# A change to a kernel

A Trainium2 kernel in Tile. Each change is traced through the code before it is run; then its result is given, and at the end why.

## The inputs

From the reference program:

~~~python
D_MODEL = 2048
BATCH = 1
SEQ = 256
DEPTH = 1
N_MEM = 256
HEAD_DIM = 128
N_ATTN_HEADS = 8
ATTN_WIDTH = N_ATTN_HEADS * HEAD_DIM
CONV_CH = D_MODEL // 2
MIX_WIDTH = ATTN_WIDTH + CONV_CH
IN_WIDTH = 3 * ATTN_WIDTH + 2 * CONV_CH
CONV_K = 31
MOBA_BLOCK = 256
MOBA_TOPK = 3
Q_CHUNK = 64
N_BUCKETS = 32
MAX_DISTANCE = 2048
N_CROSS_HEADS = 4
CROSS_HEAD_DIM = 128
CROSS_WIDTH = N_CROSS_HEADS * CROSS_HEAD_DIM
D_FF = 4 * D_MODEL
EPS = 1e-6
kernel_name = "hybrid_moba_conformer_xattn_block"
_drawn_inputs = setup_inputs
def setup_inputs(seed: int = 0) -> dict:
    key = jax.random.key(seed)
    ks = jax.random.split(key, 24)
    f32 = jnp.float32
    nrm = lambda k, shape, s: jax.random.normal(k, shape, f32) * s
    gain = lambda k, shape: 1.0 + 0.02 * jax.random.normal(k, shape, f32)
    L = DEPTH
    return {
        "x": jax.random.normal(ks[0], (BATCH, SEQ, D_MODEL), f32),
        "mem": jax.random.normal(ks[1], (BATCH, N_MEM, D_MODEL), f32),
        "g_mix": gain(ks[2], (L, D_MODEL)),
        "w_in": nrm(ks[3], (L, D_MODEL, IN_WIDTH), D_MODEL ** -0.5),
        "conv_w": nrm(ks[4], (L, CONV_K, CONV_CH), CONV_K ** -0.5),
        "conv_b": nrm(ks[5], (L, CONV_CH), 0.02),
        "conv_ln_g": gain(ks[6], (L, CONV_CH)),
        "conv_ln_b": nrm(ks[7], (L, CONV_CH), 0.02),
        "w_out": nrm(ks[8], (L, MIX_WIDTH, D_MODEL), MIX_WIDTH ** -0.5),
        "rel_bias": nrm(ks[9], (N_BUCKETS, N_ATTN_HEADS), 0.5),
        "g_cross": gain(ks[10], (L, D_MODEL)),
        "g_mem": gain(ks[11], (L, D_MODEL)),
        "wq_c": nrm(ks[12], (L, D_MODEL, CROSS_WIDTH), D_MODEL ** -0.5),
        "wk_c": nrm(ks[13], (L, D_MODEL, CROSS_WIDTH), D_MODEL ** -0.5),
        "wv_c": nrm(ks[14], (L, D_MODEL, CROSS_WIDTH), D_MODEL ** -0.5),
        "wo_c": nrm(ks[15], (L, CROSS_WIDTH, D_MODEL), CROSS_WIDTH ** -0.5),
        "g_mlp": gain(ks[16], (L, D_MODEL)),
        "w1": nrm(ks[17], (L, D_MODEL, D_FF), D_MODEL ** -0.5),
        "w2": nrm(ks[18], (L, D_FF, D_MODEL), D_FF ** -0.5),
        "g_final": gain(ks[19], (D_MODEL,)),
    }
def setup_inputs(seed=0):
    import zlib
    import numpy as np
    out = dict(_drawn_inputs(seed))
    spreads = {}
    factors = {'g_mix': 5.311,
     'conv_b': 3.026,
     'conv_ln_g': 5.439,
     'conv_ln_b': 6.724,
     'g_cross': 8.0,
     'g_mem': 8.0,
     'g_mlp': 10.147,
     'g_final': 8.443}
    for name, (base, spread) in spreads.items():
        noise = np.random.default_rng([zlib.crc32(name.encode()), seed]).standard_normal(out[name].shape)
        drawn = base * np.exp(spread * noise) if base else spread * noise
        out[name] = __import__('jax').numpy.asarray(drawn.astype(out[name].dtype))
    for name, factor in factors.items():
        out[name] = (out[name] * factor).astype(out[name].dtype)
    return out
~~~

## The kernel

This version passes the check below.

~~~python
import math
from contextlib import ExitStack
import concourse.bass as bass
import concourse.tile as tile
from concourse import mybir
from concourse.masks import make_identity
from concourse._compat import with_exitstack
F32 = mybir.dt.float32
F32R = mybir.dt.float32r
AF = mybir.ActivationFunctionType
OP = mybir.AluOpType
AX = mybir.AxisListType
P = 128
T = 256
D = 2048
KT = D // P
CONV_CH = 1024
CONV_K = 31
N_HEADS = 8
N_CROSS = 4
N_BUCKETS = 32
MAX_DISTANCE = 2048
EPS = 1e-6
SCALE = 128 ** -0.5
MASK = -1.0e30
U0, V0, QK0, MK0, MV0, WOUT0, WQ0, WO0, MLP0, NSTEP = 0, 16, 24, 40, 44, 48, 64, 68, 72, 200
G_MIX, G_CROSS, G_MEM, G_MLP, CB, LG, LB, CW = 0, 16, 32, 48, 64, 72, 80, 88
NPAR = CW + 8 * CONV_K
RAW_BUFS = 4
SPLIT_BUFS = 3
AHEAD = 2
WOUT_ORDER = [(0, 0), (1, 0), (2, 0), (0, 1), (1, 1), (2, 1), (3, 0), (3, 1)]
STEP_US = 5.25
PARTED = {2: (3, 7, 11), 6: (24, 28, 32), 24: (3, 7, 11), 50: (3, 7, 11), 77: (24, 28, 32),
          104: (3, 7, 11), 136: (3, 7, 11), 168: (3, 7, 11)}
WARM = 14
ROOM = 128
ACT_SHIFT = (0, 0, 96, 96)
S_SHIFT = {"a0": 32, "a1": 32, "c0": 96, "c1": 96}
MIX_STEP = 16
def bucket(d):
    half = N_BUCKETS // 2
    if d < half:
        return d
    b = half + int(math.log(d / half) / math.log(MAX_DISTANCE / half) * (N_BUCKETS - half))
    return min(b, N_BUCKETS - 1)
class Metered:
    def __init__(self, eng):
        self.eng, self.at = eng, 0.0
    def __getattr__(self, name):
        op = getattr(self.eng, name)
        def issue(out, *args, **kw):
            self.at += 0.12 + 1.05e-3 * out.free_size()
            return op(out, *args, **kw)
        return issue
class Bank:
    def __init__(self, ap):
        self.ap = ap
        self.begun = False
@with_exitstack
def tile_hybrid_block(ctx: ExitStack, tc: tile.TileContext, xT, memT, w, par, rel, gfin, out):
    nc = tc.nc
    act, dve, pool, pe = nc.scalar, Metered(nc.vector), nc.gpsimd, nc.tensor
    ctx.enter_context(tc.manual_schedule())
    sb = ctx.enter_context(tc.tile_pool(name="sb", bufs=1))
    ps = ctx.enter_context(tc.tile_pool(name="ps", bufs=1, space=bass.MemoryType.PSUM))
    dr = ctx.enter_context(tc.tile_pool(name="dr", bufs=1, space=bass.MemoryType.DRAM))
    count = [0]
    def nm(s):
        count[0] += 1
        return f"{s}_{count[0]}"
    def ring(shape=(P, 512)):
        return sb.tile(list(shape), F32, tag="ring", name=nm("ring"), bufs=7)
    def small():
        return sb.tile([P, 16], F32, tag="small", name=nm("small"), bufs=4)
    def bank(tag):
        return Bank(ps.tile([P, 512], F32, tag=tag, name=nm(tag), bufs={"mm": 4, "cv": 2, "sm": 2}[tag]))
    def mm(bk, o, lhsT, rhs, stop):
        pe.matmul(o, lhsT=lhsT, rhs=rhs, start=not bk.begun, stop=stop, skip_group_check=True)
        bk.begun = True
    def mm3(bk, o, a, b, stop):
        mm(bk, o, a[0], b[0], False)
        mm(bk, o, a[0], b[1], False)
        mm(bk, o, a[1], b[0], stop)
    ident = sb.tile([P, P], F32, name="ident")
    ones = sb.tile([P, P], F32, name="ones")
    part = sb.tile([P, NPAR], F32, name="part")
    rr = sb.tile([P, 16], F32, name="rr")
    def col(base, i):
        return part[:, base + i:base + i + 1]
    hT = [sb.tile([P, 4, T], F32, tag=f"hT{g}", name=f"hT{g}") for g in range(4)]
    raw, wh, wl = {}, {}, {}
    def load(j):
        if j < NSTEP:
            raw[j] = sb.tile([P, 2048], F32, tag="raw", name=f"raw{j}", bufs=RAW_BUFS)
            if j:
                nc.sync.dma_start(raw[j], w[j])
    nc.sync.dma_start(part[:, 0:CB], par[:, 0:CB])
    load(0)
    for i in range(4):
        act.dma_start(hT[0][:, i, :], xT[:, i, :])
        nc.sync.dma_start(raw[0][:, i * 512:(i + 1) * 512], w[0, :, i * 512:(i + 1) * 512])
    for g in range(1, 4):
        nc.sync.dma_start(hT[g], xT[:, 4 * g:4 * g + 4, :])
        load(g)
    nc.sync.dma_start(part[:, CB:], par[:, CB:])
    relt = sb.tile([8, N_BUCKETS], F32, name="relt")
    nc.sync.dma_start(relt, rel)
    pool.memset(ones, 1.0)
    make_identity(nc, ident)
    act.activation(rr[:, 14:15], ones[:, 0:1], AF.Copy)
    warm = bank("sm")
    for i in range(WARM):
        pe.transpose(warm.ap[:, (i % 4) * P:(i % 4 + 1) * P], ones, ident)
    hooks = {}
    def at(place, j, fn, frac=0):
        hooks.setdefault((place, j), []).append((frac, fn))
    def run_hooks(place, j):
        for _, fn in hooks.pop((place, j), []):
            fn()
    def split_tiles(j):
        first = MIX_STEP if V0 <= j < QK0 or MV0 <= j < WOUT0 else 0
        for x, d in (("wh", wh), ("wl", wl)):
            d[j] = sb.tile([P, 2048 + ROOM], F32R, tag=x, name=f"{x}{j}", bufs=SPLIT_BUFS)[:, first:first + 2048]
    def split_high(j):
        if j < NSTEP:
            split_tiles(j)
            act.activation(wh[j], raw[j], AF.Copy)
    def on_pool(j):
        return 8 <= j < WOUT0 and j % 7 == 4
    def split_low(j):
        if j < NSTEP:
            if on_pool(j):
                for i in range(4):
                    s = slice(i * 512, (i + 1) * 512)
                    pool.tensor_sub(wl[j][:, s], raw[j][:, s], wh[j].bitcast(F32)[:, s])
            else:
                dve.tensor_sub(wl[j], raw[j], wh[j].bitcast(F32))
    act_tiles = {}
    def shifted(tag, shift, name=None):
        t = sb.tile([P, 8 * T + ROOM], F32R, tag=tag, name=nm(name or tag))
        return tuple(t[:, shift + i * 4 * T:shift + (i + 1) * 4 * T].rearrange("p (a b) -> p a b", a=4)
                     for i in range(2))
    def new_act(g):
        act_tiles[g] = shifted(f"act{g}", (ACT_SHIFT[g] + MIX_STEP) % ROOM)
    def split_act(g, src, gain, i):
        hi, lo = act_tiles[g]
        c = col(gain, 4 * g + i)
        act.activation(hi[:, i, :], src[:, i, :], AF.Copy, scale=c)
        dve.scalar_tensor_tensor(lo[:, i, :], src[:, i, :], c, hi.bitcast(F32)[:, i, :],
                                 op0=OP.mult, op1=OP.subtract)
    def split_act_group(g, src, gain):
        new_act(g)
        for i in range(4):
            split_act(g, src, gain, i)
    def act_pair(kt):
        hi, lo = act_tiles[kt // 4]
        return hi[:, kt % 4, :], lo[:, kt % 4, :]
    class Stats:
        def __init__(self, n, eps):
            self.n, self.eps, self.acc = n, eps, None
        def add(self, src, eng):
            if self.acc is None:
                self.acc = sb.tile([P, 2, T], F32, tag="acc512", name=nm("acc512"))
                act.activation(self.acc, src, AF.Square)
            else:
                sq = ring((P, 2, T))
                act.activation(sq, src, AF.Square)
                eng.tensor_tensor(self.acc, self.acc, sq, op=OP.add)
        def group(self, src, eng):
            self.add(src[:, 0:2, :], eng)
            self.add(src[:, 2:4, :], eng)
        def fold(self):
            dve.tensor_tensor(self.acc[:, 0, :], self.acc[:, 0, :], self.acc[:, 1, :], op=OP.add)
        def totals(self):
            bk = bank("sm")
            for t in range(2):
                mm(bk, bk.ap[:, t:t + 1], self.acc[:, 0, t * P:(t + 1) * P], ones[:, 0:1], True)
            self.tot = bk.ap
        def chain(self, r):
            rsqrt(self.tot[:, 0:2], r, 2, self.n, self.eps)
    def rsqrt(tot, r, k, n, eps):
        s = small()
        v, y, a = s[:, 0:k], s[:, k:2 * k], s[:, 2 * k:3 * k]
        dve.tensor_scalar(v, tot, 1.0 / n, eps, op0=OP.mult, op1=OP.add)
        act.activation(y, v, AF.Sqrt)
        dve.reciprocal(y, y)
        dve.tensor_tensor(a, v, y, op=OP.mult)
        dve.tensor_tensor(a, a, y, op=OP.mult)
        dve.tensor_scalar(a, a, -0.5, 1.5, op0=OP.mult, op1=OP.add)
        dve.tensor_tensor(r, y, a, op=OP.mult)
    def spread(r):
        bk = bank("sm")
        for t in range(2):
            pe.transpose(bk.ap[:, t * P:(t + 1) * P], r[:, t:t + 1].to_broadcast([P, P]), ident)
        rb = sb.tile([P, T], F32, tag="Rb", name=nm("Rb"), bufs=2)
        act.copy(rb, bk.ap[:, :T])
        return rb
    def twice(rb):
        return rb.unsqueeze(1).to_broadcast([P, 2, T])
    def pair(ap):
        return ap.rearrange("p (a b) -> p a b", a=2)
    r_x, r_m, r_ln, r_1, r_2, rs_1 = (rr[:, 2 * i:2 * i + 2] for i in range(6))
    dram_rev = dr.tile([8, P * 383], F32, name="dram_rev")
    bias = sb.tile([P, 8, T], F32, tag="acc0", name="bias")
    def make_bias():
        rev = sb.tile([P, 2, T + CONV_K - 1], F32, tag="hp", name="rev", bufs=4)
        rev = rev.rearrange("p a b -> p (a b)")[0:8, 0:512]
        pool.memset(rev[:, 0:384], MASK)
        d = 0
        while d < T:
            e = d
            while e + 1 < T and bucket(e + 1) == bucket(d):
                e += 1
            b = bucket(d)
            pool.tensor_copy(rev[:, 255 - e:256 - d], relt[:, b:b + 1].to_broadcast([8, e - d + 1]))
            d = e + 1
        return rev
    def spread_bias():
        act.dma_start(dram_rev.rearrange("h (p j) -> h p j", p=P),
                      rev[:, 0:383].unsqueeze(1).to_broadcast([8, P, 383]))
    def load_bias():
        nc.sync.dma_start(bias, bass.AP(tensor=dram_rev.tensor, offset=dram_rev.offset + 127,
                                        ap=[[382, P], [P * 383, 8], [1, T]]))
    pe_units = {}
    def weight_stationary(j, banks, kg, acts, kts=4, cols=512, last=None):
        units = []
        nf = cols // P
        for i in range(kts):
            def unit(i=i):
                for m in range(nf):
                    s = slice(i * cols + m * P, i * cols + (m + 1) * P)
                    bk = banks[m // 2]
                    o = bk.ap[:, (m % 2) * T:(m % 2 + 1) * T]
                    hi, lo = acts(kg * 4 + i)
                    h, l = wh[j][:, s], wl[j][:, s]
                    for n, (a, b) in enumerate(((h, hi), (h, lo), (l, hi))):
                        stop = last and i == kts - 1 and n == 2
                        if 3 * (nf * i + m) + n in PARTED.get(j, ()):
                            mm(bk, o[:, 0:64], a, b[:, 0:64], False)
                            mm(bk, o[:, 64:], a, b[:, 64:], stop)
                        else:
                            mm(bk, o, a, b, stop)
            units.append(unit)
        return units
    def act_stationary(j, banks, kg, acts, last, ts=(0, 1), kts=4):
        units = []
        for i in range(kts):
            def unit(i=i):
                hi, lo = acts(kg * 4 + i)
                for t in ts:
                    s = slice(t * P, (t + 1) * P)
                    c = slice(i * 512, (i + 1) * 512)
                    mm3(banks[t], banks[t].ap, (hi[:, s], lo[:, s]), (wh[j][:, c], wl[j][:, c]),
                        last and i == kts - 1)
            units.append(unit)
        return units
    def block(j0, n, kind, acts, evac, place="pre", lag=0, tag="mm"):
        banks = []
        def open_banks():
            banks.extend([bank(tag), bank(tag)])
        for k in range(n):
            def make(k=k):
                if k == 0:
                    open_banks()
                return kind(j0 + k, banks, k, acts, last=(k == n - 1))
            pe_units[j0 + k] = make
        at(place, j0 + n + lag, lambda: evac(banks))
    st_x = Stats(D, EPS)
    RB = {}
    def split_both(j, g):
        new_act(g)
        split_tiles(j)
        for i in range(4):
            s = slice(i * 512, (i + 1) * 512)
            split_act(g, hT[g], G_MIX, i)
            act.activation(wh[j][:, s], raw[j][:, s], AF.Copy)
            dve.tensor_sub(wl[j][:, s], raw[j][:, s], wh[j].bitcast(F32)[:, s])
    split_both(0, 0)
    split_both(1, 1)
    for g in range(4):
        at("late", 2 + g // 2, lambda g=g: st_x.group(hT[g], dve))
    at("late", 4, st_x.fold)
    at("mid", 5, st_x.totals, 3)
    at("mid", 5, lambda: st_x.chain(r_x), 3)
    def spread_x():
        RB["x"] = spread(r_x)
        RB["qk"] = sb.tile([P, 2, T], F32, name="RbS")
        act.activation(RB["qk"][:, 0, :], RB["x"], AF.Copy, scale=SCALE)
        act.copy(RB["qk"][:, 1, :], RB["x"])
    at("mid", 6, spread_x, 1)
    background = []
    hp = {}
    csum = [None]
    def conv_ops(i):
        cv = [None]
        def begin():
            cv[0] = [bank("cv").ap[:, 0:T], bank("cv").ap[:, 0:T]]
        def tap(c, j):
            if c == 0 and j == 0:
                begin()
            src = hp[i][:, c, j:j + T]
            wc = col(CW, (2 * i + c) * CONV_K + j)
            if j == 0:
                dve.tensor_scalar(cv[0][c], src, wc, None, op0=OP.mult)
            else:
                dve.scalar_tensor_tensor(cv[0][c], src, wc, cv[0][c], op0=OP.mult, op1=OP.add)
        def evac():
            for c in range(2):
                act.activation(hp[i][:, c, CONV_K - 1:], cv[0][c], AF.Identity, bias=col(CB, 2 * i + c))
            done = hp[i][:, :, CONV_K - 1:]
            if i == 1:
                csum[0] = sb.tile([P, 2, T], F32, tag="acc512", name="csum")
                pool.tensor_add(csum[0], hp[0][:, :, CONV_K - 1:], done)
            elif i > 1:
                pool.tensor_add(csum[0], csum[0], done)
            return True
        for j in range(CONV_K):
            for c in range(2):
                background.append(lambda c=c, j=j: tap(c, j))
        background.append(evac)
    def evac_u(i, banks):
        hp[i] = sb.tile([P, 2, T + CONV_K - 1], F32, tag="hp", name=f"hp{i}", bufs=4)
        pool.memset(hp[i][:, :, 0:CONV_K - 1], 0.0)
        for c in range(2):
            t = ring((P, 2, T))
            dve.tensor_tensor(t, pair(banks[c].ap), twice(RB["x"]), op=OP.mult)
            act.activation(t[:, 1, :], t[:, 1, :], AF.Sigmoid)
            pool.tensor_mul(hp[i][:, c, CONV_K - 1:], t[:, 0, :], t[:, 1, :])
        conv_ops(i)
    for i in range(4):
        block(U0 + 4 * i, 4, weight_stationary, act_pair, lambda b, i=i: evac_u(i, b), lag=3 if i == 0 else 0)
    memraw = []
    st_m = Stats(D, EPS)
    MIX = ["a0", "a1", "c0", "c1"]
    def load_mem():
        for g in range(4):
            if g % 2 == 0:
                both = sb.tile([P, 8 * T + ROOM], F32, tag=f"mix{MIX[2 + g // 2]}", name=f"mem{g}")
            t = both[:, (g % 2) * 4 * T:(g % 2 + 1) * 4 * T].rearrange("p (a b) -> p a b", a=4)
            nc.sync.dma_start(t, memT[:, 4 * g:4 * g + 4, :])
            memraw.append(t)
    rev = make_bias()
    at("early", 8, spread_bias)
    at("early", 20, load_bias)
    at("early", 5, load_mem)
    for g in range(4):
        at("pre", 8 + g, lambda g=g: st_m.group(memraw[g], pool))
    at("late", 13, st_m.fold)
    at("mid", 15, st_m.totals, 2)
    at("mid", 15, lambda: st_m.chain(r_m), 2)
    def spread_m():
        RB["m"] = spread(r_m)
    at("mid", 16, spread_m, 2)
    for g in range(4):
        at("pre", (38, 39, 40, 42)[g], lambda g=g: split_act_group(g, memraw[g], G_MEM))
    vv = [None]
    def evac_v(b, banks):
        if b == 0:
            vv[0] = sb.tile([P, 2, 1024], F32, tag="acc1", name="vv")
        for t in range(2):
            act.activation(vv[0][:, t, b * 512:(b + 1) * 512], banks[t].ap, AF.Copy, scale=r_x[:, t:t + 1])
    for b in range(2):
        block(V0 + 4 * b, 4, act_stationary, act_pair, lambda bk, b=b: evac_v(b, bk))
    mix = {}
    def mix_tiles(key):
        if key not in mix:
            mix[key] = shifted(f"mix{key}", (S_SHIFT[key] + MIX_STEP) % ROOM)
        return mix[key]
    def evac_split(dst, i, src):
        hi, lo = dst
        act.activation(hi[:, i, :], src, AF.Copy)
        dve.tensor_sub(lo[:, i, :], src, hi.bitcast(F32)[:, i, :])
    def self_attention(b):
        st = {}
        s0 = QK0 + 4 * b + 4
        heads = (2 * b, 2 * b + 1)
        def evac_qk(banks):
            for h, bk in zip(heads, banks):
                st["qk", h] = ring((P, 2, T))
                dve.tensor_tensor(st["qk", h], pair(bk.ap), RB["qk"], op=OP.mult)
        def scores():
            for h in heads:
                bk = bank("sm")
                q, k = st["qk", h][:, 0, :], st["qk", h][:, 1, :]
                mm(bk, bk.ap[:, 0:P], q[:, 0:P], k[:, 0:P], True)
                mm(bk, bk.ap[:, P:3 * P], q[:, P:T], k, True)
                st["s", h] = bk.ap
        def softmax_a():
            for h in heads:
                pr, s = ring(), small()
                st["p", h], st["z", h] = pr, s
                for t, (lo, hi), bs in ((0, (0, P), bias[:, h, P:T]), (1, (P, 3 * P), bias[:, h, :])):
                    dve.tensor_tensor_reduce(pr[:, lo:hi], in0=st["s", h][:, lo:hi], in1=bs, scale=1.0,
                                             scalar=MASK, op0=OP.add, op1=OP.max, accum_out=s[:, t:t + 1])
                dve.tensor_scalar(s[:, 2:4], s[:, 0:2], -1.0, None, op0=OP.mult)
        def softmax_b():
            for h in heads:
                pr, s = st["p", h], st["z", h]
                for t, (lo, hi) in ((0, (0, P)), (1, (P, 3 * P))):
                    act.activation(pr[:, lo:hi], pr[:, lo:hi], AF.Exp, bias=s[:, 2 + t:3 + t],
                                   accum_out=s[:, 4 + t:5 + t])
        def softmax_c():
            for h in heads:
                pr, s = st["p", h], st["z", h]
                dve.reciprocal(s[:, 6:8], s[:, 4:6])
                for t, (lo, hi) in ((0, (0, P)), (1, (P, 3 * P))):
                    act.activation(pr[:, lo:hi], pr[:, lo:hi], AF.Copy, scale=s[:, 6 + t:7 + t])
        def transposes():
            for h in heads:
                bk = bank("sm")
                for i in range(3):
                    pe.transpose(bk.ap[:, i * P:(i + 1) * P], st["p", h][:, i * P:(i + 1) * P], ident)
                st["t", h] = ring()
                act.copy(st["t", h][:, 0:3 * P], bk.ap[:, 0:3 * P])
        def values():
            for h in heads:
                bk = bank("sm")
                c = slice(h * P, (h + 1) * P)
                mm(bk, bk.ap[:, 0:T], vv[0][:, 0, c], st["t", h][:, 0:T], False)
                mm(bk, bk.ap[:, P:T], vv[0][:, 1, c], st["t", h][:, T:3 * P], True)
                st["o", h] = bk.ap[:, 0:T]
        def evac_o():
            for h in heads:
                evac_split(mix_tiles(MIX[h // 4]), h % 4, st["o", h])
        block(QK0 + 4 * b, 4, weight_stationary, act_pair, evac_qk, place="early")
        at("post", s0, scores)
        at("pre", s0 + 1, softmax_a)
        at("late", s0 + 1, softmax_b)
        at("late", s0 + 1, softmax_c)
        at("mid", s0 + 4, transposes, 2)
        at("post", s0 + 4, values)
        at("pre", s0 + 5, evac_o)
    for b in range(4):
        self_attention(b)
    kv = [None, None, None]
    def evac_mk(banks):
        kvt = sb.tile([P, 2048], F32, tag="acc1", name="kvt")
        kv[0] = kvt[:, 0:1024].rearrange("p (a b) -> p a b", a=4)
        kv[1] = kvt[:, 1024:2048].rearrange("p (a b) -> p a b", a=2)
        for n in range(2):
            dve.tensor_tensor(kv[0][:, 2 * n:2 * n + 2, :], pair(banks[n].ap), twice(RB["m"]), op=OP.mult)
    def evac_mv(banks):
        for t in range(2):
            act.activation(kv[1][:, t, :], banks[t].ap, AF.Copy, scale=r_m[:, t:t + 1])
    block(MK0, 4, weight_stationary, act_pair, evac_mk)
    block(MV0, 4, act_stationary, act_pair, evac_mv)
    ln = {}
    st_c = Stats(CONV_CH, EPS)
    def body(i):
        return hp[i][:, :, CONV_K - 1:]
    def ln_mean():
        while background:
            background.pop(0)()
        bk = bank("sm")
        for i in range(2):
            mm(bk, bk.ap[:, 0:T], ones, csum[0][:, i, :], i == 1)
        ln["mean"] = bk.ap[:, 0:T]
    def ln_center():
        m = sb.tile([P, T], F32, tag="Rb", name="mean", bufs=2)
        act.activation(m, ln["mean"], AF.Copy, scale=-1.0 / CONV_CH)
        for i in range(4):
            dve.tensor_tensor(body(i), body(i), twice(m), op=OP.add)
        ln["sq"] = [sb.tile([P, 2, T], F32, tag="acc512", name="lnacc")] + [ring((P, 2, T)) for _ in range(3)]
        for i in range(4):
            act.activation(ln["sq"][i], body(i), AF.Square)
    def ln_sum():
        st_c.acc = ln["sq"][0]
        for i in range(1, 4):
            dve.tensor_tensor(st_c.acc, st_c.acc, ln["sq"][i], op=OP.add)
        st_c.fold()
    def ln_scale(i):
        y = body(i)
        dve.tensor_tensor(y, y, twice(RB["ln"]), op=OP.mult)
        sg, z = ring((P, 2, T)), ring((P, 2, T))
        for c in range(2):
            ct = 2 * i + c
            act.activation(sg[:, c, :], y[:, c, :], AF.Sigmoid, scale=col(LG, ct), bias=col(LB, ct))
            act.activation(z[:, c, :], y[:, c, :], AF.Identity, scale=col(LG, ct), bias=col(LB, ct))
        ln[i] = sg, z
    def ln_silu(i):
        sg, z = ln[i]
        dve.tensor_tensor(z, z, sg, op=OP.mult)
        hi, lo = mix_tiles(MIX[2 + i // 2])
        s = slice(2 * (i % 2), 2 * (i % 2) + 2)
        act.activation(hi[:, s, :], z, AF.Copy)
        dve.tensor_sub(lo[:, s, :], z, hi.bitcast(F32)[:, s, :])
    LN0 = 46
    at("mid", LN0, ln_mean, 2)
    at("post", LN0, ln_center)
    at("late", LN0 + 1, ln_sum)
    at("mid", LN0 + 2, st_c.totals, 3)
    at("mid", LN0 + 2, lambda: st_c.chain(r_ln), 3)
    def spread_ln():
        RB["ln"] = spread(r_ln)
    at("mid", LN0 + 3, spread_ln, 2)
    for i in range(4):
        at("pre", LN0 + 4 + i, lambda i=i: ln_scale(i))
        at("late", LN0 + 4 + i, lambda i=i: ln_silu(i))
    st_1 = Stats(D, EPS)
    def mix_pair(half):
        def acts(kt):
            t = mix[MIX[2 * half + kt // 4]]
            return t[0][:, kt % 4, :], t[1][:, kt % 4, :]
        return acts
    def add_residual(g, banks):
        for n in range(2):
            d = hT[g][:, 2 * n:2 * n + 2, :]
            dve.tensor_tensor(d, pair(banks[n].ap), d, op=OP.add)
    wout_banks = {}
    j = WOUT0
    for b, half in WOUT_ORDER:
        for kg in range(2):
            def make(j=j, b=b, half=half, kg=kg):
                if half == 0 and kg == 0:
                    wout_banks[b] = [bank("cv" if b == 2 else "mm"), bank("cv" if b == 2 else "mm")]
                return weight_stationary(j, wout_banks[b], kg, mix_pair(half), last=half == 1 and kg == 1)
            pe_units[j] = make
            j += 1
        if half == 1:
            def evac(b=b):
                add_residual(b, wout_banks[b])
                split_act_group(b, hT[b], G_CROSS)
                st_1.group(hT[b], dve if b == 3 else pool)
                if b == 3:
                    st_1.fold()
            at("early" if b == 3 else "pre", j, evac)
    at("post", WQ0, st_1.totals)
    def chain_1():
        st_1.chain(r_1)
        dve.tensor_scalar(rs_1, r_1, SCALE, None, op0=OP.mult)
    at("early", WQ0 + 1, chain_1)
    cx = {}
    cx_o = []
    def wq_units(h):
        def make():
            bk = cx["bank", h] = bank("cv")
            o = bk.ap[:, 0:T]
            j = WQ0 + h
            def unit(g):
                def go():
                    for i in range(4):
                        kt = 4 * g + i
                        s = slice(kt * P, (kt + 1) * P)
                        mm3(bk, o, (wh[j][:, s], wl[j][:, s]), act_pair(kt), kt == KT - 1)
                return go
            return [unit(g) for g in range(4)]
        return make
    def cx_q(h):
        cx["q", h] = ring()
        dve.tensor_copy(cx["q", h][:, 0:T], cx["bank", h].ap[:, 0:T])
    def cx_s(h):
        bk = bank("sm")
        for t in range(2):
            mm(bk, bk.ap[:, t * T:(t + 1) * T], cx["q", h][:, t * P:(t + 1) * P], kv[0][:, h, :], True)
        s, pr = small(), ring((P, 2, T))
        cx["p", h], cx["z", h] = pr, s
        sc = pair(bk.ap)
        dve.tensor_reduce(s[:, 0:2], sc, axis=AX.X, op=OP.max)
        dve.scalar_tensor_tensor(s[:, 2:4], s[:, 0:2], -1.0, rs_1, op0=OP.mult, op1=OP.mult)
        for t in range(2):
            act.activation(pr[:, t, :], sc[:, t, :], AF.Exp, bias=s[:, 2 + t:3 + t], scale=rs_1[:, t:t + 1],
                           accum_out=s[:, 4 + t:5 + t])
        dve.reciprocal(s[:, 6:8], s[:, 4:6])
        for t in range(2):
            dve.tensor_scalar(pr[:, t, :], pr[:, t, :], s[:, 6 + t:7 + t], None, op0=OP.mult)
    def cx_t(h):
        bk = bank("sm")
        for m in range(2):
            for t in range(2):
                pe.transpose(bk.ap[:, m * T + t * P:m * T + (t + 1) * P], cx["p", h][:, t, m * P:(m + 1) * P], ident)
        cx["t", h] = ring((P, 2, T))
        act.copy(cx["t", h], pair(bk.ap))
    def cx_v(h):
        bk = bank("sm")
        for m in range(2):
            mm(bk, bk.ap[:, 0:T], kv[1][:, m, h * P:(h + 1) * P], cx["t", h][:, m, :], m == 1)
        cx["o", h] = bk.ap[:, 0:T]
    def cx_e(h):
        if not cx_o:
            mix.clear()
            cx_o.append(mix_tiles("a0"))
        evac_split(cx_o[0], h, cx["o", h])
    for h in range(N_CROSS):
        pe_units[WQ0 + h] = wq_units(h)
        at("early", WQ0 + h + 1, lambda h=h: cx_q(h))
        if h < 3:
            at("mid", WQ0 + h + 1, lambda h=h: cx_s(h), 3 if h == 0 else 2)
        if h < 2:
            at("mid", WQ0 + h + 2, lambda h=h: cx_t(h), 2)
            at("post", WQ0 + h + 2, lambda h=h: cx_v(h))
            at("early", WQ0 + h + 3, lambda h=h: cx_e(h))
    wo_banks = {}
    st_2 = Stats(D, EPS)
    def wo_split0():
        both = [sb.tile([P, 8 * T + ROOM], F32R, tag=f"mix{k}", name=nm("wo0")) for k in ("a1", "c0")]
        mix_hi = [t[:, S_SHIFT[k]:S_SHIFT[k] + 1024] for t, k in zip(both, ("a1", "c0"))]
        mix_lo = [t[:, S_SHIFT[k] + 1024:S_SHIFT[k] + 2048] for t, k in zip(both, ("a1", "c0"))]
        cx["wo0"] = (mix_hi, mix_lo)
        for i in range(2):
            s = slice(i * 1024, (i + 1) * 1024)
            act.activation(mix_hi[i], raw[WO0][:, s], AF.Copy)
        for i in range(2):
            s = slice(i * 1024, (i + 1) * 1024)
            dve.tensor_sub(mix_lo[i], raw[WO0][:, s], mix_hi[i].bitcast(F32))
    def wo_unit(b, k):
        def go():
            if b not in wo_banks:
                wo_banks[b] = [bank("cv" if b == 2 else "mm"), bank("cv" if b == 2 else "mm")]
            banks = wo_banks[b]
            rhs = (cx_o[0][0][:, k, :], cx_o[0][1][:, k, :])
            for m in range(4):
                if b == 0:
                    s = slice((k % 2) * 512 + m * P, (k % 2) * 512 + (m + 1) * P)
                    lhs = (cx["wo0"][0][k // 2][:, s], cx["wo0"][1][k // 2][:, s])
                else:
                    s = slice(k * 512 + m * P, k * 512 + (m + 1) * P)
                    lhs = (wh[WO0 + b][:, s], wl[WO0 + b][:, s])
                bk = banks[m // 2]
                mm3(bk, bk.ap[:, (m % 2) * T:(m % 2 + 1) * T], lhs, rhs, k == 3)
        return go
    U = wo_unit
    wo_plan = {
        68: [lambda: cx_t(2), U(0, 0), lambda: cx_s(3), U(0, 1), lambda: cx_v(2), U(1, 0), lambda: cx_e(2)],
        69: [U(1, 1), lambda: cx_t(3), U(0, 2), lambda: cx_v(3), U(1, 2), lambda: cx_e(3)],
        70: [U(0, 3), U(1, 3), U(2, 0), U(2, 1)],
        71: [U(2, 2), U(2, 3), U(3, 0), U(3, 1), U(3, 2), U(3, 3)],
    }
    for jj, plan in wo_plan.items():
        pe_units[jj] = lambda plan=plan: plan
    def wo_split(b):
        split_act_group(b, hT[b], G_MLP)
    def wo_add(b):
        add_residual(b, wo_banks[b])
    def wo_turn():
        wo_add(0)
        split(71)
        wo_add(1)
        wo_split(0)
        split(72)
    at("post", 70, wo_turn)
    at("early", 72, lambda: wo_split(1))
    at("early", 73, lambda: wo_add(2))
    at("early", 73, lambda: wo_split(2))
    at("early", 74, lambda: wo_add(3))
    at("early", 74, lambda: wo_split(3))
    at("late", 72, lambda: st_2.group(hT[0], pool))
    at("late", 73, lambda: st_2.group(hT[1], pool))
    at("late", 73, lambda: st_2.group(hT[2], pool))
    at("late", 74, lambda: st_2.group(hT[3], dve))
    at("late", 75, st_2.fold)
    at("mid", 76, st_2.totals, 2)
    at("mid", 76, lambda: st_2.chain(r_2), 2)
    def spread_2():
        RB["2"] = spread(r_2)
    at("mid", 77, spread_2, 1)
    sT = {}
    acc = []
    ssq = sb.tile([P, 32], F32, name="ssq")
    gb = []
    def evac_w1(b, banks):
        sT[b] = shifted(f"mix{MIX[b]}", S_SHIFT[MIX[b]], f"s{b}")
        for n in range(2):
            y, s = ring((P, 2, T)), ring((P, 2, T))
            d = slice(2 * n, 2 * n + 2)
            dve.scalar_tensor_tensor(y, pair(banks[n].ap), 0.0, twice(RB["2"]), op0=OP.max, op1=OP.mult)
            act.activation(s, y, AF.Square)
            act.activation(sT[b][0][:, d, :], y, AF.Square)
            dve.tensor_sub(sT[b][1][:, d, :], s, sT[b][0].bitcast(F32)[:, d, :])
    def s_pair(kt):
        hi, lo = sT[kt // 4]
        return hi[:, kt % 4, :], lo[:, kt % 4, :]
    def transpose_h(t, g):
        if not acc:
            acc.extend(sb.tile([P, D], F32, tag=f"acc{i}", name=f"acc{i}") for i in range(2))
        bk = bank("sm")
        for i in range(4):
            pe.transpose(bk.ap[:, i * P:(i + 1) * P], hT[g][:, i, t * P:(t + 1) * P], ident)
        act.copy(acc[t][:, g * 512:(g + 1) * 512], bk.ap)
    for t in range(2):
        for g in range(4):
            at("mid", MLP0 + 17 + 4 * g + t, lambda t=t, g=g: transpose_h(t, g), 2)
    def load_gfin():
        for c in range(4):
            gt = sb.tile([P, 512], F32, tag=f"hT{c}", name=f"gb{c}")
            nc.sync.dma_start(gt, gfin[c * 512:(c + 1) * 512].partition_broadcast(P))
            gb.append(gt)
    at("early", MLP0 + 40, load_gfin)
    def acc_add(t, cb, bk):
        d = acc[t][:, cb * 512:(cb + 1) * 512]
        dve.tensor_tensor(d, bk.ap, d, op=OP.add)
    def acc_square(t, cb):
        d = acc[t][:, cb * 512:(cb + 1) * 512]
        act.activation(ring(), d, AF.Square, accum_out=ssq[:, 8 * t + cb:8 * t + cb + 1])
    def prepare_gain():
        for g in gb:
            pool.tensor_scalar(g, g, -0.5, None, op0=OP.mult)
    at("late", MLP0 + 44, prepare_gain)
    def finish(t, bk):
        st = small()
        part_, v, y, a = (st[:, i:i + 1] for i in range(4))
        r = rr[:, 12 + t:13 + t]
        rows = slice(t * P, (t + 1) * P)
        dve.tensor_reduce(v, ssq[:, 8 * t:8 * t + 3], axis=AX.X, op=OP.add)
        dve.tensor_scalar(part_, v, 1.0 / D, EPS, op0=OP.mult, op1=OP.add)
        ends = [acc[t][:, 1536 + i * T:1536 + (i + 1) * T] for i in range(2)]
        for i, d in enumerate(ends):
            dve.tensor_tensor(d, bk.ap[:, i * T:(i + 1) * T], d, op=OP.add)
        for i, d in enumerate(ends):
            act.activation(ring()[:, 0:T], d, AF.Square, accum_out=ssq[:, 8 * t + 3 + i:8 * t + 4 + i])
            pool.tensor_mul(d, d, gb[3][:, i * T:(i + 1) * T])
        for i in range(2):
            dve.scalar_tensor_tensor(part_ if i == 0 else v, ssq[:, 8 * t + 3 + i:8 * t + 4 + i], 1.0 / D, part_,
                                     op0=OP.mult, op1=OP.add)
        act.activation(y, v, AF.Sqrt)
        dve.reciprocal(y, y)
        dve.scalar_tensor_tensor(a, v, y, y, op0=OP.mult, op1=OP.mult)
        dve.scalar_tensor_tensor(r, a, -3.0, y, op0=OP.add, op1=OP.mult)
        for lo, hi, on_act in ((0, 256, False), (1280, 1664, True), (256, 768, False), (1664, 2048, True),
                               (768, 1280, False)):
            d = acc[t][:, lo:hi]
            if on_act:
                act.activation(d, d, AF.Copy, scale=r)
                act.dma_start(out[rows, lo:hi], d)
            else:
                dve.tensor_scalar(d, d, r, None, op0=OP.mult)
                nc.sync.dma_start(out[rows, lo:hi], d)
    def last_units(jc, banks):
        units = []
        for half in range(2):
            o = banks[1].ap[:, half * T:(half + 1) * T]
            for kg in (2, 3):
                def unit(half=half, kg=kg, o=o):
                    for i in range(4):
                        hi, lo = s_pair(kg * 4 + i)
                        c = slice(i * 512 + half * T, i * 512 + (half + 1) * T)
                        mm3(banks[1], o, (hi[:, P:], lo[:, P:]), (wh[jc + kg][:, c], wl[jc + kg][:, c]),
                            kg == 3 and i == 3)
                units.append(unit)
        return units
    for q in range(4):
        j0 = MLP0 + 32 * q
        for b in range(4):
            block(j0 + 4 * b, 4, weight_stationary, act_pair, lambda bk, b=b: evac_w1(b, bk),
                  lag=2 if q == b == 0 else 0)
        for cb in range(4):
            jc = j0 + 16 + 4 * cb
            if q == 3 and cb == 3:
                banks = []
                def first(kg, jc=jc):
                    def make():
                        if kg == 0:
                            banks.extend([bank("mm"), bank("mm")])
                        return act_stationary(jc + kg, banks, kg, s_pair, False)
                    return make
                pe_units[jc] = first(0)
                pe_units[jc + 1] = first(1)
                pe_units[jc + 2] = lambda jc=jc: (
                    act_stationary(jc + 2, banks, 2, s_pair, False, ts=(0,))
                    + act_stationary(jc + 3, banks, 3, s_pair, True, ts=(0,)))
                pe_units[jc + 3] = lambda jc=jc: last_units(jc, banks)
                at("pre", jc + 3, lambda: finish(0, banks[0]))
                at("post", jc + 3, lambda: finish(1, banks[1]))
                continue
            def evac_w2(banks, q=q, cb=cb):
                for t in range(2):
                    acc_add(t, cb, banks[t])
                    if q == 3:
                        acc_square(t, cb)
                        d = acc[t][:, cb * 512:(cb + 1) * 512]
                        pool.tensor_mul(d, d, gb[cb])
            block(jc, 4, act_stationary, s_pair, evac_w2)
    def fill(until):
        while background and dve.at + 0.4 < until:
            if background.pop(0)():
                break
    def split(j):
        if j == WO0:
            wo_split0()
        elif j < 4:
            split_both(j, j)
        else:
            split_high(j)
            split_low(j)
    DELAYED = {70: 68, 71: 70, 72: 70, 73: 71}
    for j in range(NSTEP):
        start = STEP_US * j
        dve.at = max(dve.at, start)
        run_hooks("early", j)
        if j + AHEAD + 2 < NSTEP and j + AHEAD + 2 not in raw:
            load(j + AHEAD + 2)
        k = j + AHEAD
        if k < 4 or k == WO0:
            split(k)
            run_hooks("pre", j)
        else:
            if k not in DELAYED:
                split_high(k)
            run_hooks("pre", j)
            if on_pool(k):
                fill(start + STEP_US + 0.2)
            else:
                fill(start + 2.4)
                dve.at = max(dve.at, start + 1.9)
            if k not in DELAYED:
                split_low(k)
        run_hooks("late", j)
        fill(start + STEP_US + 0.2)
        units = pe_units[j]()
        mids = sorted(hooks.pop(("mid", j), []), key=lambda x: x[0])
        for i, u in enumerate(units):
            while mids and mids[0][0] <= i:
                mids.pop(0)[1]()
            u()
        for _, fn in mids:
            fn()
        run_hooks("post", j)
        for k, place in DELAYED.items():
            if place == j and k not in wh:
                split(k)
    assert not hooks, list(hooks)
def weight_chunks(np, w_in, wk, wv, w_out, wq, wo, w1, w2):
    chunks = []
    def put(cols, rows):
        a = cols[rows]
        chunks.append(a.reshape(-1, P, a.shape[1]).transpose(1, 0, 2).reshape(P, 2048))
    def rows(g):
        return slice(g * 512, (g + 1) * 512)
    for i in range(4):
        c = np.concatenate([w_in[:, base + ct * P:base + (ct + 1) * P]
                            for ct in (2 * i, 2 * i + 1) for base in (3072, 4096)], axis=1)
        for g in range(4):
            put(c, rows(g))
    for b in range(2):
        for g in range(4):
            put(w_in[:, 2048 + b * 512:2048 + (b + 1) * 512], rows(g))
    for b in range(4):
        c = np.concatenate([w_in[:, base + h * P:base + (h + 1) * P]
                            for h in (2 * b, 2 * b + 1) for base in (0, 1024)], axis=1)
        for g in range(4):
            put(c, rows(g))
    for c in (wk, wv):
        for g in range(4):
            put(c, rows(g))
    for b, half in WOUT_ORDER:
        for g in range(2):
            put(w_out[:, b * 512:(b + 1) * 512], rows(2 * half + g))
    for h in range(N_CROSS):
        put(wq[:, h * P:(h + 1) * P], slice(None))
    for b in range(4):
        put(wo[:, b * 512:(b + 1) * 512], slice(None))
    for q in range(4):
        for b in range(4):
            for g in range(4):
                put(w1[:, q * 2048 + b * 512:q * 2048 + (b + 1) * 512], rows(g))
        for cb in range(4):
            for g in range(4):
                put(w2[:, cb * 512:(cb + 1) * 512], rows(4 * q + g))
    return np.stack(chunks)
def kernel(**inputs):
    import numpy as np
    import concourse.bacc as bacc
    from concourse.bass_utils import run_bass_kernel_spmd
    a = {k: np.asarray(v) for k, v in inputs.items()}
    def features(v):
        return np.ascontiguousarray(v.reshape(T, KT, P).transpose(2, 1, 0))
    def cols(v):
        return v.reshape(-1, P).T
    conv_w = a["conv_w"][0].reshape(CONV_K, 8, P).transpose(2, 1, 0).reshape(P, 8 * CONV_K)
    host = {
        "xT": features(a["x"][0]),
        "memT": features(a["mem"][0]),
        "w": weight_chunks(np, a["w_in"][0], a["wk_c"][0], a["wv_c"][0], a["w_out"][0], a["wq_c"][0],
                           a["wo_c"][0], a["w1"][0], a["w2"][0]),
        "par": np.ascontiguousarray(np.concatenate(
            [cols(a["g_mix"][0]), cols(a["g_cross"][0]), cols(a["g_mem"][0]), cols(a["g_mlp"][0]),
             cols(a["conv_b"][0]), cols(a["conv_ln_g"][0]), cols(a["conv_ln_b"][0]), conv_w], axis=1)),
        "rel": np.ascontiguousarray(a["rel_bias"].T),
        "gfin": np.ascontiguousarray(a["g_final"]),
    }
    nc = bacc.Bacc("TRN2", target_bir_lowering=False, num_devices=1, dynamic_dma_scratch_size=1024)
    arrays, args = {}, []
    for name, v in host.items():
        arrays[f"in_{name}_dram"] = v
        args.append(nc.dram_tensor(f"in_{name}_dram", v.shape, mybir.dt.from_np(v.dtype), kind="ExternalInput").ap())
    args.append(nc.dram_tensor("out_0_dram", (T, D), F32, kind="ExternalOutput").ap())
    with tile.TileContext(nc) as tc:
        tile_hybrid_block(tc, *args)
    r = run_bass_kernel_spmd(nc, [arrays], core_ids=[0])
    return r.results[0]["out_0_dram"].reshape(1, T, D)
~~~

## The check

Each version is built for the chip and then run in the instruction-level simulator with its race detector on. The run must end, and the outputs must be finite and agree with the reference within bounds. A version can fail by a data race, a semaphore race, a deadlock, NaN or inf, wrong values, a read of memory that it has not written, or a refusal by the build. The simulator fills memory that was never written with NaN and refuses most reads of bytes that still belong to an earlier tile. Tile gives a tile its slot at its first write; tiles of one tag take their slots in the order in which the code first writes them, while other ready work may be reordered; a deadlock over slots is found when the kernel is built.

## Change 1, to the kernel above

~~~diff
--- before.py
+++ after.py
@@ -116,7 +116,7 @@
     def at(place, j, fn, frac=0):
         hooks.setdefault((place, j), []).append((frac, fn))
     def run_hooks(place, j):
-        for _, fn in hooks.pop((place, j), []):
+        for _, fn in sorted(hooks.pop((place, j), []), key=lambda x: x[0]):
             fn()
     def split_tiles(j):
         first = MIX_STEP if V0 <= j < QK0 or MV0 <= j < WOUT0 else 0
@@ -429,7 +429,7 @@
         at("late", s0 + 1, softmax_b)
         at("late", s0 + 1, softmax_c)
         at("mid", s0 + 4, transposes, 2)
-        at("post", s0 + 4, values)
+        at("post", s0 + 4, values, 1)
         at("pre", s0 + 5, evac_o)
     for b in range(4):
         self_attention(b)
~~~

### Trace

1. The hunks.
 - Hunk 1: `run_hooks` now walks its list sorted by `frac`. It serves the places "early", "pre", "late" and "post"; "mid" is popped separately and was already sorted.
 - Hunk 2: `values` moves from frac 0 to frac 1 at `("post", s0 + 4)`. It touches PSUM tag "sm" (bufs 2), `vv[0]` and the ring tiles `st["t", h]`. No shape, index or size changes.

2. Does the sort disturb any other list? Python's sort is stable and its key is `x[0]`, so the functions are never compared. Non-mid calls such as `at("late", 4, st_x.fold)`, `at("pre", s0 + 5, evac_o)` and the one in `block` leave `frac=0`. The fracs 1, 2 and 3 elsewhere all belong to "mid". Only lists containing `values` can change, so hunk 1 alone is inert.

3. Which lists contain `values`? With QK0 = 24, `s0 = QK0 + 4*b + 4` gives 28, 32, 36, 40, so `values` sits at post 32, 36, 40, 44. `scores` sits at post 28, 32, 36, 40. Collisions are therefore:
 - j=32: values(b=0) with scores(b=1).
 - j=36: values(1) with scores(2).
 - j=40: values(2) with scores(3).
 - j=44: values(3) alone, no change.
 The loop registers b=0 first, so the old order at 32 was values(0), scores(1). The new order is scores(1), values(0).

4. Do the operands still exist under either order? values(0) reads `st["t", 0]` and `st["t", 1]`, written by `transposes` at mid 32, and `vv[0]`, filled after the V blocks. scores(1) reads `st["qk", 2]` and `st["qk", 3]`, written by `evac_qk` at early 32. All are traced before post 32. Data dependencies close; each matmul group begins in its own fresh `Bank`, so `start=not bk.begun` is unaffected.

5. Does the bank rotation survive? Tag "sm" has two slots. `transposes` at mid 32 takes two banks, each released by `act.copy(st["t", h]...)`. Next, scores(1) opens two, for heads 2 and 3, and both slots are full. values(0) then opens a bank for head 0: its first write needs the bank of head 2's scores back. The readers of that bank are the two `dve.tensor_tensor_reduce(... in0=st["s", h] ...)` calls in softmax_a(1).

6. Where is softmax_a(1)? At `("pre", s0 + 1)` = pre 33. evac_o(0) is at `("pre", s0 + 5)` = pre 33 too. Registration puts evac_o(0) first, since self_attention(0) runs before self_attention(1); both have frac 0, so the sort keeps that order. The DVE program at step 33 is therefore:
 - evac_o(0), head 0: `dve.tensor_sub(lo[:, i, :], src, hi...)`, then the same for head 1.
 - softmax_a(1): reductions for heads 2 and 3.
 The first `tensor_sub` reads `src = st["o", 0]`, the bank values(0) writes, and `hi`, which ACT computes from that same bank.

7. Was the old order safe with the same two slots? There values(0) took both banks, and scores(1) waited on evac_o(0). evac_o(0) depended only on values(0), already ahead on PE. DVE then went on to softmax_a(1), which waited for scores(1). No cycle; the hook order at pre 33 matched the bank order at post 32.

8. In the new order: values(0) on PE waits for softmax_a(1) on DVE to free a bank. softmax_a(1) stands behind evac_o(0)'s `tensor_sub` on DVE. That `tensor_sub` waits for values(0). This closes a cycle. The Trainium skill's PSUM page states that the VectorE queue is strict FIFO, so the chip cannot pass the blocked instruction.

9. Could the scheduler lift softmax_a(1) above evac_o(0)? Its reductions need only scores(1), `bias` and ring/small tiles, so a free reorder would escape. But the kernel enters `tc.manual_schedule()`, and its whole hook scheme places work by code order. That call's body is not printed; its name points to each engine's traced order being kept. No third "sm" slot exists: `{"mm": 4, "cv": 2, "sm": 2}`.

10. Remaining places: j=36 and j=40 repeat the same cycle at pre 37 and pre 41. j=44 has no partner. No space, legality or numeric change appears, and PE writes to a reused bank would still await its readers.

11. The fault met first is the slot cycle at step 32/33, present whenever DVE keeps code order; the slack is only in an unseen reorder. Wrong values or a race have no path here. The forecast is a deadlock, expected at build time.

Verdict before the run: it deadlocks (chance of passing: 8 in 100).

### Result

The version deadlocked.

~~~text
DeadlockException: Deadlock detected!
Tile raw39_2386 (needed by I-2387, InstDMACopy from kernel.py::97) is waiting for a slot of tag 'raw' of pool 'sb' (bufs=4); all of that tag's slots are held by raw35_2090, raw36_2156, raw37_2244, raw38_2324.
Tile sm_80_2238 (needed by I-2239, InstMatmult from kernel.py::79) is waiting for a slot of tag 'sm' of pool 'ps' (bufs=2); all of that tag's slots are held by sm_78_2232, sm_79_2235.
If the tiles on a line above must be live at the same time, raise bufs= for their tag or give some of them another tag.
  line 887, in kernel: with tile.TileContext(nc) as tc:
~~~

## Trying a fix

Step 8 found this fault: sm_80 is the first bank of `values` at step 32, while sm_78 and sm_79 hold the scores of heads 2 and 3. The raw39 line follows, because `split_low(35)` queues behind `evac_o`. `softmax_a` must precede `evac_o`.

~~~diff
--- before.py
+++ after.py
@@ -431,5 +431,5 @@
         at("mid", s0 + 4, transposes, 2)
         at("post", s0 + 4, values, 1)
-        at("pre", s0 + 5, evac_o)
+        at("pre", s0 + 5, evac_o, 1)
     for b in range(4):
         self_attention(b)
~~~

The sorted list now puts `softmax_a(1)` before `evac_o(0)` at pre 33, and likewise at 37 and 41. The reductions need only finished scores, so they free both banks, then `values` and `evac_o` follow. The next "sm" user, `transposes` at step 36, comes after `evac_o`. Seven "ring" slots suffice: two transposed tiles stay live, two more are opened, and the "qk" tiles end with the scores. A hidden later slot cycle is the remaining, small risk. Chance of passing: 93 in 100.

The patched version passed the check.

The run confirms that `evac_o` at frac 1 cures the cycle at steps 32, 36 and 40 with both hunks kept; the patched version was not run on a chip. It gives up `evac_o` running ahead of the next reductions. Not only the scores are needed: `softmax_a` also reads `bias[:, h, P:T]` and opens ring and small tiles. And "must precede" holds only while `scores` opens its banks first; putting `values` first again is another place to mend.

## Why change 1 failed

The deciding rule is the message's: a tile waits until a slot of its tag is free. Before the change, registration order ran `values` ahead of `scores` at post 32, which matched `evac_o` ahead of `softmax_a` at pre 33. That the traced order of an engine's work stays fixed rests on `tc.manual_schedule()`, whose body is not printed, and is borne out by the results.

On a chip. The build stops while the instructions are being ordered, so no program exists and nothing reaches a chip.

The trace in hindsight. Steps 5, 6 and 8 hold and decided it: two "sm" slots, `evac_o` registered ahead of `softmax_a` at pre 33, and the resulting cycle.

Step 9 rested on a left-out line, the body of `tc.manual_schedule()`; the result bears out that the reductions were not lifted above `evac_o`. The cycles of step 10 at pre 37 and pre 41 were not shown by a run of their own, since the build stopped at the first; in the patched version the same frac covers them. The trace did not foresee the "raw" line, which is a consequence of the same block. Hunk 1 is inert alone, as step 2 says, but the patched version relies on its sort at "pre" as well as at "post".

To carry over. When a change reorders two callbacks that open tiles of one tag, compare the new opening order with the fixed order in which a later engine program drains those tiles; with as many tiles open as slots, a mismatch can close a cycle.
